# A change to a kernel

A Trainium2 kernel in Tile for eight cores. Each change is traced through the code before it is run; then its result is given, and at the end why.

## The inputs

From the reference program:

~~~python
D_MODEL = 1024
BATCH = 1
SEQ = 512
DEPTH = 2
N_MIXERS = 2
N_A = (DEPTH + 1) // 2
N_B = DEPTH // 2
D_RNN = 1280
LRU_BLOCKS = 16
LRU_BLOCK_W = D_RNN // LRU_BLOCKS
LRU_C = 8.0
LRU_CONV_W = 4
ATTN_GROUPS = ((128, 1), (512, 4), (2048, 16))
N_GROUPS = len(ATTN_GROUPS)
N_HEADS = 16
HEAD_DIM = D_MODEL // N_HEADS
D_ATTN = N_HEADS * HEAD_DIM
D_FF = 2816
FF_CONV_W = 3
LN_EPS = 1e-5
DN_ALPHA = (2 * DEPTH) ** 0.25
DN_BETA = (8 * DEPTH) ** -0.25
NEG = -1e30
kernel_name = "hybrid_rglru_dilated_attn_encoder"
_drawn_inputs = setup_float32
def setup_float32(seed: int = 0) -> dict:
    key = jax.random.key(0)
    ks = jax.random.split(key, 20)
    f32 = jnp.float32
    nrm = lambda k, shape, scale: jax.random.normal(k, shape, f32) * scale
    u = jax.random.uniform(ks[9], (N_A, 2, D_RNN), f32, 0.9, 0.999)
    a0 = u ** (1.0 / LRU_C)
    return {
        "x": jax.random.normal(ks[0], (BATCH, SEQ, D_MODEL), f32),
        "ln_g": 1.0 + nrm(ks[1], (DEPTH, 2, D_MODEL), 0.02),
        "ln_b": nrm(ks[2], (DEPTH, 2, D_MODEL), 0.02),
        "rg_w_in": nrm(ks[3], (N_A, D_MODEL, 2 * D_RNN), D_MODEL ** -0.5),
        "rg_conv_w": nrm(ks[4], (N_A, LRU_CONV_W, D_RNN), LRU_CONV_W ** -0.5),
        "rg_conv_b": nrm(ks[5], (N_A, D_RNN), 0.01),
        "rg_w_a": nrm(ks[6], (N_A, 2, LRU_BLOCKS, LRU_BLOCK_W, LRU_BLOCK_W), LRU_BLOCK_W ** -0.5),
        "rg_b_a": nrm(ks[7], (N_A, 2, D_RNN), 0.01),
        "rg_w_x": nrm(ks[8], (N_A, 2, LRU_BLOCKS, LRU_BLOCK_W, LRU_BLOCK_W), LRU_BLOCK_W ** -0.5),
        "rg_b_x": nrm(ks[10], (N_A, 2, D_RNN), 0.01),
        "rg_lam": jnp.log(a0) - jnp.log1p(-a0),
        "rg_w_out": nrm(ks[11], (N_A, D_RNN, D_MODEL), DN_BETA * D_RNN ** -0.5),
        "at_w_qkv": nrm(ks[12], (N_B, D_MODEL, N_GROUPS * 3 * D_ATTN), D_MODEL ** -0.5),
        "at_w_o": nrm(ks[13], (N_B, D_ATTN, D_MODEL), DN_BETA * D_ATTN ** -0.5),
        "ff_w_up": nrm(ks[14], (DEPTH, D_MODEL, 2 * D_FF), D_MODEL ** -0.5),
        "ff_conv_w": nrm(ks[15], (DEPTH, FF_CONV_W, D_FF), FF_CONV_W ** -0.5),
        "ff_conv_b": nrm(ks[16], (DEPTH, D_FF), 0.01),
        "ff_w_down": nrm(ks[17], (DEPTH, D_FF, D_MODEL), DN_BETA * D_FF ** -0.5),
    }
def setup_float32(seed=0):
    import zlib
    import numpy as np
    out = dict(_drawn_inputs(seed))
    spreads = {}
    factors = {'rg_conv_b': 2.672, 'rg_b_a': 64.0, 'rg_b_x': 64.0, 'ff_conv_b': 8.0}
    for name, (base, spread) in spreads.items():
        noise = np.random.default_rng([zlib.crc32(name.encode()), seed]).standard_normal(out[name].shape)
        drawn = base * np.exp(spread * noise) if base else spread * noise
        out[name] = __import__('jax').numpy.asarray(drawn.astype(out[name].dtype))
    for name, factor in factors.items():
        out[name] = (out[name] * factor).astype(out[name].dtype)
    return out
def setup_inputs():
    return {k: jnp.asarray(v).astype(jnp.bfloat16) for k, v in setup_float32(0).items()}
~~~

## The kernel

This version passes the check below. Parts that the changes do not touch are left out, as marked.

~~~python
import numpy as np
from concourse import mybir
import concourse.bass as bass
AF = mybir.ActivationFunctionType
ALU = mybir.AluOpType
AX = mybir.AxisListType
BF = mybir.dt.bfloat16
F32 = mybir.dt.float32
ALPHA = 4.0 ** 0.25
EPS = 1e-5
BIG = 1e30
NH = 2
M = 64 // NH
NQ = 128 // M
CW = 1024 // NQ
HS = 512 // NH
TW = (128, 128, 96)
# ... lines 18 to 22 left out
        "rg_w_a": (None, None, a, None, None),
        "rg_b_a": (None, None, a),
        "rg_w_x": (None, None, a, None, None),
        "rg_b_x": (None, None, a),
        "rg_lam": (None, None, a),
        "ff_conv_w": (None, None, a),
        "ff_conv_b": (None, a),
    }
# ... lines 31 to 37 stand in the diff
    a = np.abs(p[:, None] - p[None, :])
    d1 = np.where(a <= 64, 4.0 * a, BIG)
    d2 = np.where(a % 4 == 0, 4.0 * a, BIG)
    e1 = (p[:, None] % 32) == np.arange(32)[None, :]
    e2 = (p[:, None] // 4) == np.arange(32)[None, :]
    el = (p[:, None] // 32) == np.arange(4)[None, :]
    er = (p[:, None] % 4) == np.arange(4)[None, :]
    b16 = np.concatenate([d0, d1, d2, e1, e2, el, er], axis=1)
    sl = np.exp2(-8.0 * np.arange(1, 17, dtype=np.float32) / 16).astype(np.float32)
    import ml_dtypes
    sc = np.zeros((8, 128, 2), np.float32)
    for r in range(8):
        sc[r, :, 0], sc[r, :, 1] = -8.0 * sl[2 * r], -8.0 * sl[2 * r + 1]
    return b16.astype(ml_dtypes.bfloat16), pm.astype(np.float32), sc
def kernel(tc, ins, outs):
    nc = tc.nc
    V, A, P, T, SY = nc.vector, nc.scalar, nc.gpsimd, nc.tensor, nc.sync
# ... lines 55 to 57 left out
    pm_d = nc.inline_tensor(pm_np, name="tpm")
    sc_d = nc.inline_tensor(sc_np, name="tsc")
    cst = tc.sbuf_pool(name="cst", bufs=1)
    big = tc.sbuf_pool(name="big", bufs=5)
    work = tc.sbuf_pool(name="work", bufs=2)
    psm = tc.psum_pool(name="psm", bufs=5)
    psz = tc.psum_pool(name="psz", bufs=2)
    pst = tc.psum_pool(name="pst", bufs=1)
    with cst as cp, big as bp, work as wp, psm as pm, psz as pz, pst as pt:
        rgp_cm = tc.sbuf_pool(name="rgp", bufs=1)
        rp = rgp_cm.__enter__()
        xrp_cm = tc.sbuf_pool(name="xrp", bufs=1)
# ... lines 70 to 74 left out
        identt = cp.tile([128, 128], BF, name="ident")
        P.memset(identt[:], 0.0)
        P.affine_select(out=identt[:], in_=identt[:], compare_op=ALU.not_equal, fill=1.0, base=0,
                        pattern=[[-1, 128]], channel_multiplier=1)
        ident = identt[:]
        tin = pt.tile([128, 512], F32, name="tin")
        def gate(inst, on):
            tc.add_manual_dep(inst.ins, on.ins.name,
                              mybir.DependencyInfo(mybir.DependencyClass.Sync, mybir.DependencyReason.DATA), reason="pacing")
        def order(inst, on):
            tc.add_manual_dep(inst.ins, on.ins.name,
                              mybir.DependencyInfo(mybir.DependencyClass.NoSync, mybir.DependencyReason.DATA), reason="order")
        def mmtile():
            return pm.tile([128, 512], F32, name="mmt", tag="mm")
        def warm(n, src=None):
            dst = mmtile()
            for _ in range(n):
                w = wrm if src is None else src
                k = w.shape[0]
                T.matmul(dst[:, 256:512], lhsT=wrm[0:k, 0:128], rhs=w[:, 0:256], start=True, stop=True, skip_group_check=True)
        A.preload_act_table_set("softplus")
        for t in (0, 2):
            A.dma_start(out=xr[:, t:t + 2, :], in_=xsrc[:, t:t + 2, :])
        win = rp.tile([128, 8, 2, 160], BF, name="win")
        wsrc = ins["rg_w_in"][0].rearrange("(k p) (g c) -> p k g c", p=128, g=2)
        prg = cp.tile([11, 192], BF, name="prg")
        SY.dma_start(out=prg[0:4, 0:160], in_=ins["rg_conv_w"][0])
        SY.dma_start(out=prg[4:5, 0:160], in_=ins["rg_conv_b"][:, :])
        SY.dma_start(out=prg[5:7, 0:160], in_=ins["rg_b_a"][0])
        SY.dma_start(out=prg[7:9, 0:160], in_=ins["rg_b_x"][0])
        SY.dma_start(out=prg[9:11, 0:160], in_=ins["rg_lam"][0])
        pid = SY.partition_id()
        for g in (1, 0):
            SY.dma_start(out=win[:, :, g, :], in_=wsrc[:, :, g, bass.ds(pid * 160, 160)])
        V.memset(tin[:], 0.0)
        warm(14)
        wA = rp.tile([128, 2, 2, 160], BF, name="wA")
        wB = rp.tile([32, 2, 2, 160], BF, name="wB")
        P.memset(wA[:], 0.0)
        P.memset(wB[:, :, :, 0:80], 0.0)
        for gi, nm in enumerate(("rg_w_a", "rg_w_x")):
            src = ins[nm][0].rearrange("d n c e -> n c d e")
            P.dma_start(out=wA[0:80, gi, :, 0:80], in_=src[0])
            P.dma_start(out=wA[80:128, gi, :, 80:160], in_=src[1, 0:48])
            P.dma_start(out=wB[:, gi, :, 80:160], in_=src[1, 48:80])
# ... lines 120 to 127 stand in the diff
        for b in range(2):
            w = bp.tile([128, 8, 1024], BF, name=f"wout{b}", tag="w16")
            wsr = ins["rg_w_out"][0].rearrange("(r c) n -> c r n", c=160)
            SY.dma_start(out=w[0:(128, 32)[b]], in_=wsr[(0, 128)[b]:(128, 160)[b]])
            wout.append(w)
        wup = []
        wdn = []
        usr = [ins["ff_w_up"][l].rearrange("(k p) (g c) -> p k g c", p=128, g=2) for l in range(2)]
        dsr = [ins["ff_w_down"][l].rearrange("(r c) n -> c r n", c=352) for l in range(2)]
        def load(out, src, on):
            dm = SY.dma_start(out=out, in_=src)
            if on is not None:
                gate(dm, on)
        def load_up(l, on=None, mid=None):
            w = cp.tile([128, 8, 2, 352], BF, name=f"wup{l}", tag="wup")
# ... lines 143 to 146 left out
            wup.append(w)
        def load_dn(l, t, hf, on=None, n=4):
            if hf == 0:
                wdn[l].append(bp.tile([128, 8, 1024], BF, name=f"wdn{l}{t}", tag="w16"))
            w = wdn[l][t]
            load(w[0:TW[t], hf * 4:hf * 4 + n, :], dsr[l][t * 128:t * 128 + TW[t], hf * 4:hf * 4 + n, :], on)
        xot = cp.tile([128, NH, CW], BF, name="xot")
        for q in range(NQ):
            SY.dma_start(out=xot[q * M:(q + 1) * M, :, :],
                         in_=ins["x"][0].rearrange("(h n) (q c) -> q n h c", h=NH, q=NQ)[q, bass.ds(pid * M, M)])
        xo = [xot[:, h, :] for h in range(NH)]
        grow = cp.tile([128, 4, CW], BF, name="grow")
        brow = cp.tile([128, 4, CW], BF, name="brow")
# ... lines 160 to 171 left out
        def ctile(shape, name, dt=BF):
            return cp.tile(shape, dt, name=name)
        xT = [[ctile([128, 8, HS], f"xT{s}_{h}") for h in range(NH)] for s in range(2)]
        xT.append(xT[0])
        yR = [ctile([128, 8, 2, M], f"yR{h}") for h in range(NH)]
# ... lines 177 to 181 left out
        hS = [hS0, hS0]
        oS = [ctile([128, 8, M], f"oS{h}") for h in range(NH)]
# ... lines 184 to 191 left out
        def tr_ps():
            return pm.tile([128, 1024], BF, name="trp", tag="mm")
# ... lines 194 to 196 left out
        def prep():
            prt = cp.tile([128, 2, 16], F32, name="prt")
            V.tensor_copy(prg[:, 160:192], prg[:, 128:160])
            pp = tr_ps()
# ... lines 201 to 215 left out
        for t in range(4):
            if t == 2:
                prt, hb, kk, nkk, pu3 = prep()
            pp = tr_ps()
# ... lines 220 to 228 left out
        dgB = rp.tile([32, 4, 32], BF, name="dgB")
# ... lines 230 to 234 left out
        V.tensor_scalar(out=nkk[:], in0=kk[:], scalar1=4.0, scalar2=0.0, op0=ALU.mult, op1=ALU.add)
        V.tensor_scalar(out=kk[:], in0=kk[:], scalar1=-4.0, scalar2=0.0, op0=ALU.mult, op1=ALU.add)
        V.tensor_scalar(out=hb[:], in0=pu3[:, :, 0:2], scalar1=0.5, scalar2=0.0, op0=ALU.mult, op1=ALU.add)
        warm(6)
        ms1.__exit__(None, None, None)
        xrp_cm.__exit__(None, None, None)
        mhalf = cp.tile([128, 1], F32, name="mhalf")
        P.memset(mhalf[:], -0.5)
        res = []
        for h in range(NH):
            r0 = cp.tile([128, CW], BF, name=f"res0_{h}")
            P.tensor_scalar(out=r0[:], in0=xo[h], scalar1=ALPHA, scalar2=0.0, op0=ALU.mult, op1=ALU.add)
            res.append(r0)
        with tc.collective(replica_groups=[list(range(8))], shared_outs=shared, sems=8 * NH) as cc, \
# ... lines 249 to 258 left out
            rtp_cm = tc.sbuf_pool(name="rtp", bufs=1, reuse_waits="tile")
            rtp = rtp_cm.__enter__()
            def inproj(ps, g, c0, n):
                for k in range(8):
                    T.matmul(ps, lhsT=win[:, k, g, c0:c0 + n], rhs=xT0[:, k, :], start=(k == 0), stop=(k == 7))
            ms2 = tc.manual_schedule(engines={mybir.EngineType.DVE})
            ms2.__enter__()
            urs, pus = [], []
            for c0, n in ((0, 128), (128, 32)):
                pus.append(mmtile())
                ur = rtp.tile([n, 516], BF, name=f"ur{c0}")
# ... lines 270 to 297 stand in the diff
                         tile_position=(0, 32))
            V.tensor_scalar(out=uB[32:64], in0=pc[32:64, :], scalar1=prt[32:64, 1, 4:5], scalar2=0.0, op0=ALU.add, op1=ALU.add)
            ms2.__exit__(None, None, None)
            fft = cp.tile([128, 3, 8], F32, name="fft")
            pp = tr_ps()
            for t in range(3):
                T.transpose(pp[0:TW[t], t * 8:t * 8 + 8], pff[:, t * 128:t * 128 + TW[t]], ident[0:8, 0:8])
            V.tensor_copy(fft[:, 0:2, :], pp[:, 0:16].rearrange("p (b c) -> p b c", b=2))
            V.tensor_copy(fft[0:96, 2, :], pp[0:96, 16:24])
            def gates(u, gi):
                if u < 2:
                    return gp[u, gi]
                ps = mmtile()
                T.matmul(ps[0:32, :], lhsT=wA[:, gi, 0, 128:160], rhs=uA[:], start=True, stop=False)
                T.matmul(ps[0:32, :], lhsT=wB[:, gi, 0, 128:160], rhs=uB[0:32, :], start=False, stop=True)
                T.matmul(ps[32:64, :], lhsT=wB[:, gi, 1, 128:160], rhs=uB[0:32, ::-1], start=True, stop=False, tile_position=(0, 32))
                T.matmul(ps[32:64, :], lhsT=wA[:, gi, 1, 128:160], rhs=uA[:, ::-1], start=False, stop=True, tile_position=(0, 32))
                return ps
            aas, qs, ius = [], [], []
            for u in range(3):
                n = NP[u]
                pa, px = gates(u, 0), gates(u, 1)
                t1 = rtp.tile([128, 512], F32, name=f"ta{u}", tag="ta", bufs=2)
                A.activation(out=t1[0:n], in_=pa[0:n, :], func=AF.Tanh, scale=0.5, bias=hb[0:n, u, 0:1])
                t2 = rtp.tile([128, 512], BF, name=f"ti{u}", tag="ti", bufs=2)
                A.activation(out=t2[0:n], in_=px[0:n, :], func=AF.Tanh, scale=0.5, bias=hb[0:n, u, 1:2])
                a_ = rtp.tile([n, 512], F32, name=f"aa{u}")
                A.activation(out=a_[:], in_=t1[0:n], func=AF.Exp, scale=kk[0:n, u:u + 1], bias=kk[0:n, u:u + 1])
                th_ = rtp.tile([128, 512], BF, name=f"th{u}", tag="th", bufs=2)
                A.activation(out=th_[0:n], in_=t1[0:n], func=AF.Tanh, scale=nkk[0:n, u:u + 1], bias=nkk[0:n, u:u + 1])
                a2_ = rtp.tile([128, 512], BF, name=f"a2{u}", tag="a2", bufs=2)
                P.tensor_tensor(out=a2_[0:n], in0=a_[:], in1=a_[:], op=ALU.mult)
# ... lines 330 to 352 left out
            for u in (0, 2, 1):
                (P if u == 1 else V).tensor_tensor(out=ius[u][:], in0=ius[u][:], in1=qs[u][:], op=ALU.mult)
                t = rtp.tile([NP[u], 512], BF, name=f"hs{u}")
                sl = slice(None, None, -1) if u == 1 else slice(None)
                V.tensor_tensor_scan(out=t[:, sl], data0=aas[u][:, sl], data1=ius[u][:, sl], initial=0.0, op0=ALU.mult, op1=ALU.add)
                hs[u] = t
                if u == 2:
                    V.tensor_tensor(out=hB[:], in0=hs[2][0:32], in1=hs[2][32:64, ::-1], op=ALU.add)
            for h in range(NH):
                P.tensor_tensor(out=yS[h][0:32, :, 1, :], in0=hB[:, h * HS:(h + 1) * HS].rearrange("p (s i) -> p s i", s=8),
                                in1=gl[1][:, h * HS:(h + 1) * HS].rearrange("p (s i) -> p s i", s=8), op=ALU.mult)
            for h in range(NH):
                hv = slice(h * HS, (h + 1) * HS)
                V.tensor_tensor(out=hs[0][:, hv], in0=hs[0][:, hv], in1=hs[1][:, hv], op=ALU.add)
                V.tensor_tensor(out=yS[h][:, :, 0, :], in0=hs[0][:, hv].rearrange("p (s i) -> p s i", s=8),
                                in1=gl[0][:, hv].rearrange("p (s i) -> p s i", s=8), op=ALU.mult)
            ms4.__exit__(None, None, None)
            for h in range(NH):
                a2a(yR[h], yS[h], "R p S b n -> S p R b n")
            warm(1, src=hs[2])
            warm(4)
            warm(1, src=hs[1])
            warm(10)
            rtp_cm.__exit__(None, None, None)
            rgp_cm.__exit__(None, None, None)
            def proj(z, lts, rhs_fn, rs, firsts):
                T.matmul(z[:, 0:CW], lhsT=ident, rhs=rs[:], start=True, stop=False, skip_group_check=True)
                n = len(lts)
                for j, lt in enumerate(lts):
                    for q in range(NQ):
                        m = T.matmul(z[q * M:(q + 1) * M, 0:CW], lhsT=lt, rhs=rhs_fn(j, q), start=False, stop=(j == n - 1),
                                     tile_position=(0, q * M), skip_group_check=True)
                        firsts.append(m)
                    yield
            def lnorm(h, z, s):
                bs = wp.tile([128, 6], F32, name="bs")
                st = wp.tile([128, 2], F32, name="st")
                V.bn_stats(out=bs[:], in_=z[:, 0:CW])
                V.bn_aggr(out=st[:], in_=bs[:])
# ... lines 392 to 404 stand in the diff
                V.scalar_tensor_tensor(out=xn[:], in0=zg[:], scalar=rstd[:, 0:1], in1=brow[:, s, :], op0=ALU.mult, op1=ALU.add)
                if s == 3:
                    allg(fR[h][:], fS[h][:], "R p c -> S p R c")
                    for q in range(NQ):
                        dst = outs[0][0].rearrange("(h s i) (q c) -> h q i s c", h=NH, i=M, q=NQ)[h, q]
                        (SY if q % 2 else A).dma_start(out=dst, in_=fR[h][q * M:(q + 1) * M])
                    yield
                    return
                yield
                pp = tr_ps()
                nt = CW // 128
                for t in range(nt):
                    T.transpose(pp[:, t * 128:(t + 1) * 128], xn[:, t * 128:(t + 1) * 128], ident)
                V.tensor_copy(xS[s][h][:].rearrange("p (q t) i -> p t q i", t=nt),
                              pp[:, 0:nt * 128].rearrange("p (t q i) -> p t q i", t=nt, q=NQ))
                allg(xT[s][h][:].rearrange("p k (r n) -> p k r n", r=8), xS[s][h][:], "R p k n -> S p k R n")
                rn = cp.tile([128, CW], BF, name=f"res{s + 1}_{h}", tag=f"res_{h}", bufs=2)
                P.tensor_scalar(out=rn[:], in0=xn[:], scalar1=ALPHA, scalar2=0.0, op0=ALU.mult, op1=ALU.add)
                res[h] = rn
                yield
            def run(g, n=1000):
# ... lines 426 to 432 stand in the diff
                if hook:
                    hook("dnA", f0[0])
                ms5 = tc.manual_schedule(engines={mybir.EngineType.DVE})
                ms5.__enter__()
                l0 = lnorm(0, zs[0], s)
                next(l0)
                p1 = proj(zs[1], lts[1], rhs_fn, res[1], f1)
                run(p1, b1)
                next(l0)
                run(p1, b2)
                run(l0)
                run(p1)
                if hook:
# ... lines 446 to 482 stand in the diff
                    acc = wp.tile([128, 3, HS], F32, name="acc", bufs=1)
                    ge = wp.tile([128, 3, HS], BF, name="ge", bufs=1)
                    def tap(t, k, a, b, src):
                        w = TW[t]
                        V.scalar_tensor_tensor(out=acc[0:w, t, a:b], in0=src, scalar=fft[0:w, t, l * 3 + k:l * 3 + k + 1],
# ... lines 488 to 498 stand in the diff
                        if h:
# ... lines 500 to 506 stand in the diff
                    if not h:
                        for t in range(3):
                            w = TW[t]
                            ph = tin[:, 8 + t:9 + t]
                            for k in range(8):
                                T.matmul(ph[0:w, 0:1], lhsT=wup[l][:, k, 1, t * 128:t * 128 + w],
                                         rhs=xin[1][:, k, 0:1], start=(k == 0), stop=(k == 7))
                        for t in range(3):
# ... lines 515 to 534 stand in the diff
            qsrc = ins["at_w_qkv"][0].rearrange("(k p) (j c) -> p k j c", p=128, j=9)
            def load_qkv(js, on):
                for j in js:
                    load(wqkv[:, :, j, :], qsrc[:, :, j, bass.ds(pid * 128, 128)], on)
            wo = bp.tile([128, 8, 1024], BF, name="wo", tag="w16")
            osrc = ins["at_w_o"][0].rearrange("(r p) n -> p r n", p=128)
            def hook0(at, on):
                if at == "upA":
                    load_dn(0, 1, 1, on)
                    load_dn(0, 2, 0, on)
# ... lines 545 to 551 stand in the diff
                    load_qkv((4,), on)
                elif at == "lnB":
                    load_qkv((6, 7, 5), on)
# ... lines 555 to 566 stand in the diff
                return m
            def qk_ev(g, which):
                ps = qk[g, which]
                t = ap_.tile([128, 512], BF, name=f"qk{g}{which}")
                if g == 0:
                    o_ap, i_ap = t[:], ps[:]
                else:
                    o_ap = t[:].rearrange("p (r a) -> p a r", r=4)
                    i_ap = ps[:].rearrange("p (a r) -> p a r", r=4)
# ... lines 576 to 586 stand in the diff
                m = qk_mm(g, w, 1)
                if i == 0:
                    for r0 in range(0, 8, 4):
                        load(wo[:, r0:r0 + 4], osrc[:, r0:r0 + 4], m)
                    load_up(1, m)
                    load_dn(1, 0, 0, m)
                    load_dn(1, 0, 1, m)
# ... lines 594 to 597 left out
                if pl is None:
                    pl = A.preload_act_table_set("natural_log_exp_and_others")
                    order(pl, ev)
            for h in range(NH):
                V.tensor_copy(x2c[:, :, h * HS:(h + 1) * HS], x2[h][:])
            va = ap_.tile([128, 12, 4, 64], BF, name="va")
            gate(P.memset(va[:, :, 1:3, :], 1.0), first_qk)
            bias = cp.tile([128, 2, 512], F32, name="bias")
            for hd in range(2):
# ... lines 607 to 612 stand in the diff
                return (64 if t == 0 else 0), (192 if t == 3 else 256)
            def values_band():
                ps = pz.tile([128, 512], F32, name="vb", tag="z")
                for m in range(3):
                    for k in range(8):
                        T.matmul(ps[:, m * 128:(m + 1) * 128], lhsT=x2c[:, k, m * 128 + 64:m * 128 + 192], rhs=wqkv[:, k, 2, :],
                                 start=(k == 0), stop=(k == 7))
                for p0, c0 in ((0, 448), (64, 0)):
# ... lines 621 to 632 stand in the diff
                for i in ts:
                    ps = mmtile()
                    for t in (2 * i, 2 * i + 1):
                        c = (t % 2) * 256
                        if t < 4:
                            c0, c1 = band(t)
                            T.matmul(ps[:, c + c0:c + c1], lhsT=qk[0, 0][lo:hi, t * 128:(t + 1) * 128],
                                     rhs=qk[0, 1][lo:hi, t * 128 - 64 + c0:t * 128 - 64 + c1], start=True, stop=True, skip_group_check=True)
                        else:
                            r = t - 4
                            for g in (1, 2):
                                T.matmul(ps[:, c + (g - 1) * 128:c + g * 128], lhsT=qk[g, 0][lo:hi, r * 128:(r + 1) * 128],
                                         rhs=qk[g, 1][lo:hi, r * 128:(r + 1) * 128], start=True, stop=True, skip_group_check=True)
                    for t in (2 * i, 2 * i + 1):
                        c = (t % 2) * 256
                        c0, c1 = band(t) if t < 4 else (0, 256)
# ... lines 649 to 655 stand in the diff
                V.tensor_tensor(out=ra[:], in0=e1.unsqueeze(2).broadcast_to([128, 32, 4]),
                                in1=mb[:, 4:8].unsqueeze(1).broadcast_to([128, 32, 4]), op=ALU.mult)
# ... lines 658 to 663 stand in the diff
                V.tensor_tensor(out=nmx[:, hd, :], in0=pd, in1=mb[:], op=ALU.min)
                for t in range(8):
                    c0, c1 = band(t) if t < 4 else (0, 256)
                    order(A.activation(out=pr[:, hd, t, c0:c1], in_=s32[:, hd, t, c0:c1], func=AF.Exp, bias=nmx[:, hd, t:t + 1]), pl)
            def prob_t(hd):
                out = []
                for u in range(2):
# ... lines 671 to 691 stand in the diff
                ops = pz.tile([128, 512], F32, name=f"o{hd}", tag="z")
                def vh(i):
                    return va[:, i, 2 * hd:2 * hd + 2, :].rearrange("p c d -> p (c d)")
                first = True
                for t in range(4):
                    for sd in range(2):
                        T.matmul(ops[:, t * 128:(t + 1) * 128], lhsT=vh((t + sd + 3) % 4),
                                 rhs=pTs[0][:, (2 * t + sd) * 128:(2 * t + sd + 1) * 128],
                                 start=first, stop=False, skip_group_check=True)
                        first = False
                for r in range(4):
                    for g in range(2):
# ... lines 704 to 716 stand in the diff
            scores(1, (0, 1))
            for w in range(2):
                qk_mm(2, w, 0)
                qk_mm(2, w, 1)
# ... lines 721 to 742 stand in the diff
~~~

## The check

Each version is built for the chip and then run in the instruction-level simulator with its race detector on. The run must end, and the outputs must be finite and agree with the reference within bounds. A version can fail by a data race, a semaphore race, a deadlock, NaN or inf, wrong values, a read of memory that it has not written, or a refusal by the build. The simulator fills memory that was never written with NaN and refuses most reads of bytes that still belong to an earlier tile. Tile gives a tile its slot at its first write; tiles of one tag take their slots in the order in which the code first writes them, while other ready work may be reordered; a deadlock over slots is found when the kernel is built.

## Change 1, to the kernel above

~~~diff
--- before.py
+++ after.py
@@ -31,7 +31,6 @@
 def _tables():
     p = np.arange(128)
     pm = ((p[:, None] % M) == (p[None, :] % M)) / float(NQ)
-    pm = np.concatenate([pm, -pm], axis=1)
     c = np.arange(256)
     d0 = np.abs(p[:, None] - (c[None, :] - 64)).astype(np.float64)
     d0 = np.where(d0 <= 64, d0, BIG)
@@ -120,8 +119,8 @@
         pff = cp.tile([8, 352], BF, name="pff")
         A.dma_start(out=pff[0:6, :], in_=ins["ff_conv_w"].rearrange("l k c -> (l k) c"))
         A.dma_start(out=pff[6:8, :], in_=ins["ff_conv_b"][:, :])
-        pmt = cp.tile([128, 2, 128], F32, name="pmt")
-        SY.dma_start(out=pmt[:], in_=pm_d[:].rearrange("p (a m) -> p a m", a=2))
+        pmt = cp.tile([128, 128], F32, name="pmt")
+        SY.dma_start(out=pmt[:], in_=pm_d[:])
         scs = cp.tile([128, 2], F32, name="scs")
         SY.dma_start(out=scs[:], in_=sc_d[bass.ds(pid, 1)].rearrange("r p c -> (r p) c"))
         wout = []
@@ -270,28 +269,28 @@
                 P.memset(ur[:, 0:2], 0.0)
                 P.memset(ur[:, 514:516], 0.0)
                 urs.append(ur)
+            inproj(pus[1][0:32, :], 1, 128, 32)
+            A.copy(urs[1][:, 2:514], pus[1][0:32, :])
             inproj(pus[0][:], 1, 0, 128)
             A.copy(urs[0][:, 2:514], pus[0][:])
-            inproj(pus[1][0:32, :], 1, 128, 32)
-            A.copy(urs[1][:, 2:514], pus[1][0:32, :])
+            pc = mmtile()
+            for k in range(4):
+                T.matmul(pc[0:32, :], lhsT=dgB[:, k, :], rhs=urs[1][:, k:k + 512], start=(k == 0), stop=(k == 3))
+            uB = rtp.tile([64, 512], BF, name="uB")
+            V.tensor_scalar(out=uB[0:32], in0=pc[0:32, :], scalar1=prt[0:32, 1, 4:5], scalar2=0.0, op0=ALU.add, op1=ALU.add)
             pc = mmtile()
             for k in range(4):
                 T.matmul(pc[:], lhsT=dgA[:, k, :], rhs=urs[0][:, k:k + 512], start=(k == 0), stop=(k == 3))
             uA = rtp.tile([128, 512], BF, name="uA")
-            V.tensor_scalar(out=uA[:], in0=pc[:], scalar1=prt[:, 0, 4:5], scalar2=0.0, op0=ALU.add, op1=ALU.add)
-            pc = mmtile()
-            for k in range(4):
-                T.matmul(pc[0:32, :], lhsT=dgB[:, k, :], rhs=urs[1][:, k:k + 512], start=(k == 0), stop=(k == 3))
-            uB = rtp.tile([64, 512], BF, name="uB")
-            A.activation(out=uB[0:32], in_=pc[0:32, :], func=AF.Identity, bias=prt[0:32, 1, 4:5])
+            A.activation(out=uA[:], in_=pc[:], func=AF.Identity, bias=prt[:, 0, 4:5])
             us = (uA, uA, uB)
             NP = (128, 128, 64)
             gp = {}
             for key in ((0, 0), (0, 1), (1, 0), (1, 1)):
                 gp[key] = mmtile()
-                T.matmul(gp[key][:], lhsT=wA[:, key[1], key[0], 0:128], rhs=uA[:], start=True, stop=False)
+                T.matmul(gp[key][:], lhsT=wB[:, key[1], key[0], 0:128], rhs=uB[0:32, :], start=True, stop=False)
             for key in ((0, 0), (0, 1), (1, 0), (1, 1)):
-                T.matmul(gp[key][:], lhsT=wB[:, key[1], key[0], 0:128], rhs=uB[0:32, :], start=False, stop=True)
+                T.matmul(gp[key][:], lhsT=wA[:, key[1], key[0], 0:128], rhs=uA[:], start=False, stop=True)
             pc = mmtile()
             for k in range(4):
                 T.matmul(pc[32:64, :], lhsT=dgB[:, k, :], rhs=urs[1][:, k:k + 512][:, ::-1], start=(k == 0), stop=(k == 3),
@@ -392,13 +391,12 @@
                 V.scalar_tensor_tensor(out=st[:, 1:2], in0=st[:, 0:1], scalar=st[:, 0:1], in1=st[:, 1:2], op0=ALU.mult, op1=ALU.add)
                 yield
                 pstat = tin[:, h * 4:h * 4 + 4]
-                T.matmul(pstat[:, 0:2], lhsT=pmt[:, 0, :], rhs=st[:], start=True, stop=True, skip_group_check=True)
-                T.matmul(pstat[:, 2:3], lhsT=pmt[:, 1, :], rhs=st[:, 0:1], start=True, stop=True, skip_group_check=True)
+                T.matmul(pstat[:, 0:2], lhsT=pmt[:], rhs=st[:], start=True, stop=True, skip_group_check=True)
                 var = wp.tile([128, 1], F32, name="var")
-                V.tensor_scalar(out=var[:], in0=pstat[:, 0:1], scalar1=pstat[:, 2:3], scalar2=pstat[:, 1:2], op0=ALU.mult, op1=ALU.add)
-                V.tensor_scalar(out=var[:], in0=var[:], scalar1=0.0, scalar2=EPS, op0=ALU.max, op1=ALU.add)
+                V.tensor_scalar(out=var[:], in0=pstat[:, 0:1], scalar1=pstat[:, 0:1], scalar2=pstat[:, 1:2], op0=ALU.mult, op1=ALU.subtract)
+                V.tensor_scalar(out=var[:], in0=var[:], scalar1=-1.0, scalar2=0.0, op0=ALU.mult, op1=ALU.max)
                 rstd = wp.tile([128, 1], F32, name="rstd")
-                P.tensor_tensor(out=rstd[:], in0=var[:], in1=mhalf[:], op=ALU.pow)
+                P.tensor_scalar(out=rstd[:], in0=var[:], scalar1=EPS, scalar2=-0.5, op0=ALU.add, op1=ALU.pow)
                 zg = wp.tile([128, CW], F32, name="zg")
                 V.scalar_tensor_tensor(out=zg[:], in0=z[:, 0:CW], scalar=pstat[:, 0:1], in1=grow[:, s, :], op0=ALU.subtract, op1=ALU.mult)
                 xn = fS[h] if s == 3 else wp.tile([128, CW], BF, name="xn")
@@ -426,7 +424,7 @@
                 for _ in range(n):
                     if next(g, g) is g:
                         return
-            def mix(lts, rhs_fn, s, b1, b2, hook=None):
+            def mix(lts, rhs_fn, s, b1, b2, hook=None, inject=None):
                 zs = [pz.tile([128, 512], F32, name=f"z{s}{h}", tag="z") for h in range(NH)]
                 f0, f1 = [], []
                 run(proj(zs[0], lts[0], rhs_fn, res[0], f0))
@@ -446,37 +444,39 @@
                     hook("dnB", f1[0])
                 l1 = lnorm(1, zs[1], s)
                 next(l1)
-                warm(3)
+                warm(8)
                 if hook:
                     hook("lnB", f1[-1])
                 next(l1)
-                warm(9)
+                warm(8)
+                if inject:
+                    inject()
                 run(l1)
                 ms5.__exit__(None, None, None)
-                if s < 3:
-                    warm(2)
             def hook_rg(at, on):
                 if at == "dnA":
                     load_dn(0, 1, 0, on)
-            mix([[yR[h][0:(128, 32)[b], r, b, :] for b in range(2) for r in range(8)] for h in range(NH)],
-                lambda j, q: wout[j // 8][0:(128, 32)[j // 8], j % 8, q * CW:(q + 1) * CW], 0, 5, 11, hook_rg)
-            def ffn(l, s, hook):
+            def ffn(l, s, hook, inject=None):
                 xin = xT[s]
                 edge = cp.tile([128, 3], F32, name=f"edge{l}", tag="edge")
                 def up(h):
-                    pss = []
-                    for t in range(3):
+                    ps, out = None, []
+                    for i in range(6):
+                        t, g = i % 3, i < 3
                         w = TW[t]
-                        ps = mmtile()
-                        for g in (1, 0):
-                            for k in range(8):
-                                m = T.matmul(ps[0:w, g * 256:(g + 1) * 256], lhsT=wup[l][:, k, g, t * 128:t * 128 + w],
-                                             rhs=xin[h][:, k, :], start=(k == 0), stop=(k == 7))
-                                if t == 0 and g == 1 and k == 0:
-                                    hook("up" + "AB"[h], m)
-                        pss.append(ps)
-                    pss.append(m)
-                    return pss
+                        if i % 2 == 0:
+                            ps = mmtile()
+                        c = (i % 2) * 256
+                        for k in range(8):
+                            m = T.matmul(ps[0:w, c:c + 256], lhsT=wup[l][:, k, int(g), t * 128:t * 128 + w],
+                                         rhs=xin[h][:, k, :], start=(k == 0), stop=(k == 7))
+                            if i == 0 and k == 0:
+                                hook("up" + "AB"[h], m)
+                        out.append(ps[0:w, c:c + 256])
+                        if i == 0:
+                            yield None
+                    hook("upE" + "AB"[h], m)
+                    yield out
                 def act(h, pss):
                     n = HS if h else HS - 1
                     ns = 8 if h else 7
@@ -488,11 +488,11 @@
                                                in1=acc[0:w, t, a:b], op0=ALU.mult, op1=ALU.add)
                     def prod(t, s0, s1):
                         w = TW[t]
-                        return V.tensor_tensor(out=hS[l][h][0:w, s0:s1, t, :], in0=pss[t][0:w, s0 * M:s1 * M].rearrange("p (s i) -> p s i", i=M),
+                        return V.tensor_tensor(out=hS[l][h][0:w, s0:s1, t, :], in0=pss[3 + t][:, s0 * M:s1 * M].rearrange("p (s i) -> p s i", i=M),
                                                in1=ge[0:w, t, s0 * M:s1 * M].rearrange("p (s i) -> p s i", i=M), op=ALU.mult)
                     for t in range(3):
                         w = TW[t]
-                        ps = pss[t][0:w, 256:512]
+                        ps = pss[t]
                         A.activation(out=acc[0:w, t, :], in_=ps, func=AF.Identity,
                                      scale=fft[0:w, t, l * 3 + 1:l * 3 + 2], bias=fft[0:w, t, 6 + l:7 + l])
                         tap(t, 0, 1, HS, ps[:, 0:HS - 1])
@@ -500,7 +500,7 @@
                             tap(t, 0, 0, 1, edge[0:w, t:t + 1])
                         tap(t, 2, 0, HS - 1, ps[:, 1:HS])
                         A.activation(out=ge[0:w, t, 0:n], in_=acc[0:w, t, 0:n], func=AF.Gelu_apprx_tanh)
-                        if t < 2:
+                        if t == 0:
                             pd = prod(t, 0, ns)
                         if not h:
                             V.tensor_copy(edge[0:w, t:t + 1], ps[:, HS - 1:HS])
@@ -515,20 +515,22 @@
                             tap(t, 2, n, HS, tin[0:TW[t], 8 + t:9 + t])
                         A.activation(out=ge[:, 0:2, n:HS], in_=acc[:, 0:2, n:HS], func=AF.Gelu_apprx_tanh)
                         A.activation(out=ge[0:96, 2, n:HS], in_=acc[0:96, 2, n:HS], func=AF.Gelu_apprx_tanh)
+                    pd = prod(1, 0, ns)
                     pd = prod(2, 0, ns)
                     if not h:
                         for t in range(3):
                             pd = prod(t, 7, 8)
                     a2a(hR[l][h], hS[l][h], "R p S t n -> S p R t n")
                     hook("act" + "AB"[h], pd)
-                psA = up(0)
-                act(0, psA)
-                psB = up(1)
-                hook("upE", psB[3])
-                act(1, psB)
+                ua, ub = up(0), up(1)
+                next(ua)
+                yield
+                act(0, next(ua))
+                next(ub)
+                act(1, next(ub))
                 warm(6)
                 mix([[hR[l][h][0:TW[t], r, t, :] for r in range(8) for t in range(3)] for h in range(NH)],
-                    lambda j, q: wdn[l][j % 3][0:TW[j % 3], j // 3, q * CW:(q + 1) * CW], 2 * l + 1, 2, 14, hook)
+                    lambda j, q: wdn[l][j % 3][0:TW[j % 3], j // 3, q * CW:(q + 1) * CW], 2 * l + 1, 2, 14, hook, inject)
             atp_cm = tc.sbuf_pool(name="atp", bufs=1, reuse_waits="tile")
             ap_ = atp_cm.__enter__()
             wqkv = ap_.tile([128, 8, 9, 128], BF, name="wqkv")
@@ -545,7 +547,7 @@
                     load_dn(0, 2, 1, on)
                 elif at == "actA":
                     load_qkv((0, 1), on)
-                elif at == "upE":
+                elif at == "upEB":
                     load_qkv((3,), on)
                 elif at == "dnB":
                     load(tb[:], b16_d[:], on)
@@ -555,12 +557,14 @@
             def hook1(at, on):
                 if at == "upA":
                     load_dn(1, 2, 1, on)
-            ffn(0, 0, hook0)
+            F0 = ffn(0, 0, hook0, lambda: qk_first())
+            mix([[yR[h][0:(128, 32)[b], r, b, :] for b in range(2) for r in range(8)] for h in range(NH)],
+                lambda j, q: wout[j // 8][0:(128, 32)[j // 8], j % 8, q * CW:(q + 1) * CW], 0, 5, 11, hook_rg, lambda: next(F0))
             x2 = xT[1]
             qk = {}
             def qk_mm(g, which, h):
                 if h == 0:
-                    qk[g, which] = mmtile()
+                    qk[g, which] = mmtile() if g < 2 else pz.tile([128, 512], F32, name=f"qkp{which}", tag="z")
                 for k in range(8):
                     m = T.matmul(qk[g, which][:, h * HS:(h + 1) * HS], lhsT=wqkv[:, k, g * 3 + which, :], rhs=x2[h][:, k, :],
                                  start=(k == 0), stop=(k == 7))
@@ -576,11 +580,11 @@
                 qk[g, which] = t
                 return V.tensor_copy(o_ap, i_ap) if which else A.copy(o_ap, i_ap)
             first4 = [(0, 0), (0, 1), (1, 0), (1, 1)]
-            for i, (g, w) in enumerate(first4):
-                m = qk_mm(g, w, 0)
-                if i == 0:
-                    first_qk = m
-                    load_qkv((8, 2), m)
+            def qk_first():
+                load_qkv((8, 2), qk_mm(0, 0, 0))
+            run(F0)
+            for g, w in first4[1:]:
+                first_qk = qk_mm(g, w, 0)
             x2c = ap_.tile([128, 8, 512], BF, name="x2c")
             pl = None
             for i, (g, w) in enumerate(first4):
@@ -607,6 +611,8 @@
                 P.tensor_scalar(out=bias[:, hd, :], in0=tb[:, 0:512], scalar1=scs[:, hd:hd + 1], scalar2=0.0, op0=ALU.mult, op1=ALU.add)
             s32 = bp.tile([128, 2, 8, 256], F32, name="s32", tag="w16")
             pr = ap_.tile([128, 2, 8, 256], BF, name="pr")
+            gate(P.memset(pr[:, :, 0, 0:64], 0.0), first_qk)
+            gate(P.memset(pr[:, :, 3, 192:256], 0.0), first_qk)
             mx = ap_.tile([128, 2, 8], F32, name="mx")
             nmx = ap_.tile([128, 2, 8], F32, name="nmx")
             def band(t):
@@ -621,12 +627,12 @@
                     for k in range(8):
                         T.matmul(ps[p0:p0 + 64, 384:512], lhsT=x2c[:, k, c0:c0 + 64], rhs=wqkv[:, k, 2, :], start=(k == 0), stop=(k == 7),
                                  tile_position=(0, p0))
-                A.copy(va[:, 0:4, 0::3, :], ps[:].rearrange("p (m c d) -> p m c d", m=4, c=2))
+                V.tensor_copy(va[:, 0:4, 0::3, :], ps[:].rearrange("p (m c d) -> p m c d", m=4, c=2))
             def values_dil(r):
                 ps = pz.tile([128, 512], F32, name=f"v{r}", tag="z")
                 for k in range(8):
                     T.matmul(ps[:, 0:256], lhsT=x2c[:, k, r::4], rhs=wqkv[:, k, 5::3, :], start=(k == 0), stop=(k == 7))
-                A.copy(va[:].rearrange("p (g r) c d -> p g r c d", g=3)[:, 1:3, r, 0::3, :],
+                (V.tensor_copy if r == 3 else A.copy)(va[:].rearrange("p (g r) c d -> p g r c d", g=3)[:, 1:3, r, 0::3, :],
                        ps[:, 0:256].rearrange("p (g c d) -> p g c d", g=2, c=2))
             def scores(hd, ts):
                 lo, hi = hd * 64, hd * 64 + 64
@@ -649,7 +655,8 @@
                         bi = bias[:, hd, c0:c1] if t < 4 else bias[:, hd, 256:512]
                         V.tensor_tensor_reduce(out=s32[:, hd, t, c0:c1], in0=ps[:, c + c0:c + c1], in1=bi, scale=0.125, scalar=-3e38,
                                                op0=ALU.add, op1=ALU.max, accum_out=mx[:, hd, t:t + 1])
-            def joint_max(hd):
+            jm = {}
+            def jm_prep(hd):
                 mb = ap_.tile([128, 8], BF, name="mb", bufs=2)
                 V.tensor_scalar(out=mb[:], in0=mx[:, hd, :], scalar1=-1.0, scalar2=0.0, op0=ALU.mult, op1=ALU.add)
                 ra = ap_.tile([128, 32, 4], BF, name="ra", bufs=2)
@@ -658,6 +665,9 @@
                 rb = ap_.tile([128, 4, 32], BF, name="rb", bufs=2)
                 V.tensor_tensor(out=rb[:], in0=e2.unsqueeze(1).broadcast_to([128, 4, 32]),
                                 in1=mb[:, 0:4].unsqueeze(2).broadcast_to([128, 4, 32]), op=ALU.mult)
+                jm[hd] = mb, ra, rb
+            def joint_max(hd):
+                mb, ra, rb = jm[hd]
                 pd = tin[:, 16 + 8 * hd:24 + 8 * hd]
                 T.matmul(pd[:, 0:4], lhsT=ra[:].rearrange("p a r -> p (a r)"), rhs=el, start=True, stop=True, skip_group_check=True)
                 T.matmul(pd[:, 4:8], lhsT=rb[:].rearrange("p t a -> p (t a)"), rhs=er, start=True, stop=True, skip_group_check=True)
@@ -671,21 +681,9 @@
                     pp = tr_ps()
                     for i in range(8):
                         t, sd = 4 * u + i // 2, i % 2
-                        if t == 0 and sd == 0:
-                            T.transpose(pp[64:128, 0:128], pr[:, hd, 0, 64:128], ident, tile_position=(0, 64))
-                        elif t == 3 and sd == 1:
-                            T.transpose(pp[0:64, i * 128:(i + 1) * 128], pr[:, hd, 3, 128:192], ident)
-                        else:
-                            T.transpose(pp[:, i * 128:(i + 1) * 128], pr[:, hd, t, sd * 128:(sd + 1) * 128], ident)
-                    pT = ap_.tile([128, 1024], BF, name=f"pT{hd}{u}", tag=f"pT{u}")
-                    if u == 0:
-                        gate(P.memset(pT[0:64, 0:128], 0.0), first_qk)
-                        gate(P.memset(pT[64:128, 896:1024], 0.0), first_qk)
-                        V.tensor_copy(pT[:, 128:896], pp[:, 128:896])
-                        A.copy(pT[64:128, 0:128], pp[64:128, 0:128])
-                        A.copy(pT[0:64, 896:1024], pp[0:64, 896:1024])
-                    else:
-                        V.tensor_copy(pT[:], pp[:])
+                        T.transpose(pp[:, i * 128:(i + 1) * 128], pr[:, hd, t, sd * 128:(sd + 1) * 128], ident)
+                    pT = ap_.tile([128, 1024], BF, name=f"pT{hd}{u}", tag=f"pT{u}", bufs=2)
+                    (A.copy if hd and u else V.tensor_copy)(pT[:], pp[:])
                     out.append(pT)
                 return out
             def attend(hd, pTs):
@@ -704,13 +702,13 @@
                         T.matmul(ops[:, r:512:4], lhsT=vh(4 + 4 * g + r), rhs=pTs[1][:, (2 * r + g) * 128:(2 * r + g + 1) * 128],
                                  start=False, stop=(g == 1), skip_group_check=True)
                 vs, ds_ = (slice(0, 64), slice(64, 128)) if hd == 0 else (slice(64, 128), slice(0, 64))
-                ld = ap_.tile([128, 512], F32, name="ld")
-                order(A.activation(out=ld[vs, :], in_=ops[ds_, :], func=AF.Ln), pl)
-                rc = ld
-                A.activation(out=rc[vs, :], in_=ld[vs, :], func=AF.Exp, scale=-1.0)
+                ld = ap_.tile([128, 512], F32, name="ld", bufs=2)
                 for h in range(NH):
-                    V.tensor_tensor(out=oS[h][vs], in0=ops[vs, h * HS:(h + 1) * HS].rearrange("p (s i) -> p s i", s=8),
-                                    in1=rc[vs, h * HS:(h + 1) * HS].rearrange("p (s i) -> p s i", s=8), op=ALU.mult)
+                    hv = slice(h * HS, (h + 1) * HS)
+                    order(A.activation(out=ld[vs, hv], in_=ops[ds_, hv], func=AF.Ln), pl)
+                    A.activation(out=ld[vs, hv], in_=ld[vs, hv], func=AF.Exp, scale=-1.0)
+                    V.tensor_tensor(out=oS[h][vs], in0=ops[vs, hv].rearrange("p (s i) -> p s i", s=8),
+                                    in1=ld[vs, hv].rearrange("p (s i) -> p s i", s=8), op=ALU.mult)
             ms3 = tc.manual_schedule(engines={mybir.EngineType.DVE})
             ms3.__enter__()
             scores(0, (0, 1))
@@ -721,22 +719,25 @@
                 qk_ev(2, w)
             values_dil(0)
             scores(0, (2, 3))
+            jm_prep(0)
+            scores(1, (2,))
             values_dil(1)
+            values_dil(2)
             joint_max(0)
-            scores(1, (2, 3))
-            values_dil(2)
+            scores(1, (3,))
+            jm_prep(1)
+            values_dil(3)
             joint_max(1)
-            values_dil(3)
             values_band()
-            pT0 = prob_t(0)
-            attend(0, pT0)
-            pT1 = prob_t(1)
-            attend(1, pT1)
+            pTs = prob_t(0), prob_t(1)
+            attend(0, pTs[0])
+            attend(1, pTs[1])
             ms3.__exit__(None, None, None)
             for h in range(NH):
                 a2a(oR[h], oS[h], "R p S n -> S p R n")
             warm(14)
+            F1 = ffn(1, 2, hook1)
             mix([[oR[h][:, r, :] for r in range(8)] for h in range(NH)],
-                lambda j, q: wo[:, j, q * CW:(q + 1) * CW], 2, 8, 0)
+                lambda j, q: wo[:, j, q * CW:(q + 1) * CW], 2, 8, 0, None, lambda: next(F1))
             atp_cm.__exit__(None, None, None)
-            ffn(1, 2, hook1)
+            run(F1)
~~~

### Trace

1. Hunks in order.
 - `pm` loses its negated half; `pmt` becomes [128, 128] F32.
 - Input conv: the 32-channel part goes first; `uB` moves to DVE, `uA` to ACT; gate groups start with `wB`. Tag "mm".
 - `lnorm`: one statistics matmul into `tin`; new arithmetic for `var` and `rstd`.
 - `mix` gets `inject`; `ffn` and `up` become generators; `up` packs six chunks into three mm banks.
 - `act`: new indices, and `prod(1)` moves.
 - `hook0` answers "upEB"; F0, `qk_first` and F1 interleave phases; qk group 2 moves to tag "z".
 - `pr` edge memsets; `prob_t` loses its special cases; `pT` and `ld` get two buffers; `attend` works by halves; the score order changes.

2. Statistics. `pm` averages over NQ = 4 partitions, so `pstat[:, 0:2]` holds the mean and the mean of squares. Does the sign survive? The first `tensor_scalar` gives m*m − E2, the second multiplies by −1 and takes max with 0, so `var` is max(E2 − m², 0). Pool computes (var + EPS)^−0.5 on SBUF operands, the old EPS value in effect. Column 2 of `pstat` has no reader left. The pointer scalars lie in PSUM with a single PSUM tensor input, as the two-input rule of the Trainium skill's PSUM page permits. `pmt[:]` is filled whole by its DMA from the narrower table.

3. Conv. `pus` is built as tiles 0 and 1, but the first write now goes to `pus[1]`. Could slots cross? The slot is given at first write: pus1, pus0, pc, pc, then four gp tiles. Five slots serve these because pus1 and pus0 are read by `A.copy`, the first pc by the DVE `uB` and the second by the ACT `uA`, none of which needs a gp tile. With four gp banks held, the third pc is the fifth; its reader writes `uB[32:64]`. The slots close.

4. Gate groups. Each starts with K = 32 over all 128 output columns and adds the K = 128 product. `first_mm` therefore covers all four quadrants of the bank, and the second matmul adds. `wB` columns 0:80 are zeroed and 80:160 loaded, so columns 0:128 are written. The sums match the earlier ones apart from rounding. `prt[0:32, 1, 4:5]` and `prt[:, 0, 4:5]` keep their roles.

5. Generator control. `next(F0)` in the first mix enters `ffn`, makes `ua` and `ub`, and `next(ua)` emits chunk 0 and returns None. `run(F0)` later resumes at `act(0, next(ua))`, which gets `out`. `ub` is advanced twice, None then `out`. Can a name be missing? `lambda: qk_first()` is called only inside `run(F0)`, after `x2`, `qk`, `qk_mm` and `qk_first` exist. F1 is made before the third mix and has no inject of its own. `run` stops when `next(g, g)` returns g. The control flow holds.

6. Chunk indices. i = 0..2 give t = 0, 1, 2 with g True (weight half 1); i = 3..5 give the same t with half 0. Tiles: {g t0, g t1}, {g t2, v t0}, {v t1, v t2}. `act` reads gates at `pss[t]` and values at `pss[3 + t]`, where the old code read g = 1 from columns 256:512 as the gate. Widths 128, 128, 96 are cut in the AP. Each chunk finishes before the bank's next start, so `first_mm` clears bits only under a finished sum. Chunk 1 arrives after `inject` while chunk 0 has no reader yet, and the same-bank order covers the rest.

7. Products. For h = 0, `ns` = 7: `prod(0, 0, 7)` in the loop, then 1 and 2, then slice 7 of all three after the tin taps and the second Gelu. For h = 1 all eight slices go. `hS` is complete before `a2a`.

8. Slots in `up`. Chunk 0's bank is held while `l1` takes a transpose tile. Then two more A banks, B's three: at most one wait, B's third for A's first bank. That bank is freed by gate taps and the edge copy. The tin taps need `xin[1]`, whose transpose precedes all of this. Could chunk 0 on PE block `l1`'s transposes for ever? It reads `xin[0]`, gathered by `l0`; no core's first gather depends on its second. No cycle appears.

9. qk ahead. `qk_mm(0, 0, 0)` reads `wqkv` j = 0, loaded at "actA", and `x2[0]`, gathered by `l0` of that mix. The next three use j = 1, 3, 4, loaded at "actA", "upEB" and "dnB". `up` emits "upE" + "AB", so the new name fires once. Four qk banks plus one transpose fit five slots, and the transpose is emitted before the later three. Columns 256:512 restart the bank's bits only after the first half has finished.

10. Weight buffers. `hook_rg` creates `wdn[0][1]` at "dnA", before the inject's "upA" load of its second half. `hook1`'s `wdn[1][2]` is created in a line left out; that the hook now fires earlier, still after the qk loop, leaves this order alone.

11. "z" bank: qkp0, qkp1, v0..v3, vb, o0, o1, two slots. qkp tiles are evacuated by `qk_ev` before `values_dil(0)`. v3 and vb go by DVE in its manual order, each after its own matmuls; both are read before `attend` needs slots.

12. Scores. Each head gets i = 0..3. `jm_prep(0)` follows `scores(0, (2, 3))`, `jm_prep(1)` follows `scores(1, (3,))`, so `mx` is whole; `mb`, `ra`, `rb` have two buffers for two heads.

13. Does any transpose read unwritten `pr`? Exp writes t = 0 from 64 and t = 3 to 192; the memsets fill 0:64 of t = 0 and 192:256 of t = 3 for both heads. Transposed, the zeros fall on `pT[0:64, 0:128]` and `pT[64:128, 896:1024]`, exactly the old memset blocks. Eight 128-column bf16 outputs fill one 2 KiB bank. Both heads' `pT` coexist under two buffers per tag; four transpose tiles fit five mm slots.

14. `attend`: ACT reads one partition half of `ops`, DVE the other, by column half. The Trainium skill's PSUM page allows different quadrants together, and tracked dependencies order the bank anyway. Ln, Exp and product use the same `hv`.

15. Space: `pT` adds 4 KiB, `ld` 2 KiB, `pmt` returns 512 bytes. Many cst tiles are in lines left out, so no total can be formed.

16. No fault is met. The riskiest new access is the full transpose of `pr`, closed by the two memsets; the early chunk and qk matmuls are closed by `l0`'s gather. Residual doubt lies in SBUF space and Pool `pow` through `tensor_scalar`. A pass is forecast.

Verdict before the run: it passes the check (chance of passing: 78 in 100).

### Result

The version was refused by the build.

~~~text
AssertionError: tensor_scalar on nc.gpsimd: op0=add and op1=pow must each be one of bypass, add, subtract, mult, max, min, is_equal, is_gt, is_ge, is_le, is_lt, the Pool engine's TENSOR_SCALAR op set (neuron-cc: NCC_IXCG966 "Instruction engine check failed (Pool)"; a bit-vector op pair is a Vector-engine-only form there, NCC_IBIR766). not_equal and the bit-vector ops run on nc.vector.tensor_scalar; divide, pow, mod and abs_max on neither engine's tensor_scalar
~~~

## Trying a fix

The message refuses a tensor_scalar on nc.gpsimd with op0=add and op1=pow: pow is outside Pool's TENSOR_SCALAR set, and nc.vector.tensor_scalar refuses it too. The only printed line with that pair is the new rstd line in lnorm. The change moved the EPS addition out of the second DVE instruction, which now takes mult by -1 and max with 0, and fused it with the power. A repair has to add EPS after the clamp and raise to -0.5 in an accepted form. The kernel before the change passed with a Pool tensor_tensor against mhalf, which is still allocated and set to -0.5. A separate Pool add keeps the single statistics matmul and both new DVE lines. The other printed Pool tensor_scalar lines use mult and add.

~~~diff
--- before.py
+++ after.py
@@ -397,5 +397,6 @@
                 V.tensor_scalar(out=var[:], in0=var[:], scalar1=-1.0, scalar2=0.0, op0=ALU.mult, op1=ALU.max)
                 rstd = wp.tile([128, 1], F32, name="rstd")
-                P.tensor_scalar(out=rstd[:], in0=var[:], scalar1=EPS, scalar2=-0.5, op0=ALU.add, op1=ALU.pow)
+                P.tensor_scalar(out=var[:], in0=var[:], scalar1=EPS, scalar2=0.0, op0=ALU.add, op1=ALU.add)
+                P.tensor_tensor(out=rstd[:], in0=var[:], in1=mhalf[:], op=ALU.pow)
                 zg = wp.tile([128, CW], F32, name="zg")
                 V.scalar_tensor_tensor(out=zg[:], in0=z[:, 0:CW], scalar=pstat[:, 0:1], in1=grow[:, s, :], op0=ALU.subtract, op1=ALU.mult)
~~~

The Pool tensor_scalar now carries add and add, both in the listed set, and pow returns in the tensor_tensor form that already passed. The value stays (max(E2 - m*m, 0) + EPS) to the power -0.5. The in-place add covers the same 128 partitions as its input, and Tile orders it before the power. No tile is added. What remains is what the refusal may hide: the 6 KiB more of pT and ld, and the interleaved phases. Chance of passing: 76 in 100.

The patched version was refused by the build.

~~~text
ValueError: Not enough space for pool "atp" with 59.1875 kb per partition, max_allocated=0 in MemoryType.SB. There was 58.15625 kb per partition left
Pool allocated at kernel.py:536
~~~

### A second try, on top of the first

The Pool refusal is gone; the space fault it hid now shows. Pool atp asks 59.1875 KiB per partition and 58.15625 KiB is left, so 1.03125 KiB is missing. The change added 4 KiB through bufs=2 on both pT tags and 2 KiB through bufs=2 on ld, a [128, 512] F32 tile. The ld line sets the excess off needlessly: head 0 uses only ld[0:64] and head 1 only ld[64:128], so each of its two buffers stays half unused. A repair must free at least 1.03125 KiB and keep the heads independent. One ld tile, made before attend and shared by both calls, frees 2 KiB and asks 57.1875 KiB. Two buffers per tag let both pT pairs coexist, as prob_t runs for both heads before attend, so those buffers stay.

~~~diff
--- before.py
+++ after.py
@@ -688,4 +688,5 @@
                     out.append(pT)
                 return out
+            ld = ap_.tile([128, 512], F32, name="ld")
             def attend(hd, pTs):
                 ops = pz.tile([128, 512], F32, name=f"o{hd}", tag="z")
@@ -704,5 +705,4 @@
                                  start=False, stop=(g == 1), skip_group_check=True)
                 vs, ds_ = (slice(0, 64), slice(64, 128)) if hd == 0 else (slice(64, 128), slice(0, 64))
-                ld = ap_.tile([128, 512], F32, name="ld", bufs=2)
                 for h in range(NH):
                     hv = slice(h * HS, (h + 1) * HS)
~~~

The pool falls to 57.1875 KiB, under the 58.15625 KiB left by 0.96875 KiB. Every read of ld follows an Ln write of the same partitions and columns, and the heads touch disjoint partition halves, so neither overwrites the other's values and no slot wait arises. The remaining risk is a slot deadlock or a race in the interleaved phases, which no build has yet reached; the trace found none. Chance of passing: 77 in 100.

The patched version passed the check.

The run confirms that both refusals are gone and that the whole interleaved version passes the check; the patched version was not run on a chip. The patch cures both faults. It gives up the fused Pool add and power, now two instructions, and the second `ld` buffer. Dropping only `bufs=2` there would free the same 2 KiB, but head 1's first write to `ld` would wait for head 0's last use.

## Why change 1 failed

The rule that decides the first fault comes from the message: on Pool, both ops of a `tensor_scalar` must be in its op set. Before the change, the `tensor_tensor` form with `mhalf` kept the power outside that rule.

The second rule is that an SBUF pool must fit in the space the other pools leave on each partition, and every buffer of a tag counts. Before the change, `pT` and `ld` had one buffer per tag, 6 KiB less.

On a chip. The build refuses this version, so no program exists and nothing reaches a chip.

The trace in hindsight. Step 2 went wrong. It wrote "Pool computes (var + EPS)^−0.5 on SBUF operands, the old EPS value in effect", checking memory and arithmetic but not whether Pool's `tensor_scalar` takes `pow`. Step 16 then named "Pool `pow` through `tensor_scalar`" and SBUF space as residual doubt and still forecast a pass; both doubts came true.

The diff showed the change of form: the removed line did the power by `tensor_tensor` with a constant tile made for it, `mhalf`, and every other printed Pool `tensor_scalar` uses mult and add. That is a hint, not the op list, which the message gives.

Step 15 is right that `pT` adds 4 KiB and `ld` 2 KiB, and that the printed lines give no total. The overflow could not be computed from them. What they did show is that the two heads use opposite partition halves of `ld`, so its second buffer was not needed to keep the heads apart. The patched version rests on that.

To carry over. When a change moves an ALU op from one instruction form to another on the same engine, such as `pow` from Pool's `tensor_tensor` to its `tensor_scalar`, check that the new form accepts both ops; that the engine ran the op in the old form does not show it. Where a change adds buffers and no space total can be formed, look for users that touch disjoint partitions and can share one tile.
